# A change to a kernel

A Trainium2 kernel in raw Bass. Each change is traced through the code before it is run; then its result is given, and at the end why.

## The inputs

From the reference program:

~~~python
D_MODEL = 2048
BATCH = 1
SEQ = 256
DEPTH = 1
CHUNK = 64
N_MIXERS = 4
CONV_KERNEL = 31
LN_EPS = 1e-5
RWKV_HEAD_DIM = 64
RWKV_HEADS = D_MODEL // RWKV_HEAD_DIM
DECAY_LORA = 96
AAA_LORA = 96
GATE_LORA = 256
GN_EPS = 64e-5
SHORT_KERNEL = 3
FOX_HEAD_DIM = 128
FOX_HEADS = D_MODEL // FOX_HEAD_DIM
Q_BLOCK = 128
D_FF = 4 * D_MODEL
RMS_EPS = 1e-6
D_MIX = D_MODEL
D_POOL = D_MIX // 2
POOL_WINDOWS = (2, 4, 8, 16)
N_POOL_GROUPS = len(POOL_WINDOWS)
POOL_GROUP = D_POOL // N_POOL_GROUPS
D_ATTN = D_MIX - D_POOL
N_HEADS = 8
HEAD_DIM = D_ATTN // N_HEADS
IDX_HEADS = 16
IDX_DIM = 64
INDEXER_SCALE = (IDX_HEADS * IDX_DIM) ** -0.5
MAX_TOPK = 256
N_BUCKETS = 32
MAX_DISTANCE = 128
PEER_HEADS = 8
PEER_KEYS = 128
N_EXPERTS = PEER_KEYS * PEER_KEYS
PEER_QDIM = 256
PEER_HALF = PEER_QDIM // 2
PEER_TOPK = 16
PEER_CHUNK = 128
ALPHA = (2 * DEPTH) ** 0.25
BETA = (8 * DEPTH) ** -0.25
NEG_INF = -1e30
D_IN = sum(SPLIT_SIZES)
_drawn_inputs = setup_inputs
def setup_inputs(seed=0):
    out = dict(first_inputs(seed))
    for name, value in second_inputs(seed + 1).items():
        if name != "x":
            out[name + "_2"] = value
    return out
def setup_inputs(seed=0):
    import zlib
    import numpy as np
    out = dict(_drawn_inputs(seed))
    spreads = {}
    factors = {'norm1_g': 3.041,
     'cc_b_in': 3.117,
     'cc_ln_g': 2.944,
     'cc_ln_b': 3.298,
     'ln2_b_2': 2.79,
     'norm2_g': 3.358,
     'cc_dw_b': 3.354,
     'cc_b_out': 3.996}
    for name, (base, spread) in spreads.items():
        noise = np.random.default_rng([zlib.crc32(name.encode()), seed]).standard_normal(out[name].shape)
        drawn = base * np.exp(spread * noise) if base else spread * noise
        out[name] = __import__('jax').numpy.asarray(drawn.astype(out[name].dtype))
    for name, factor in factors.items():
        out[name] = (out[name] * factor).astype(out[name].dtype)
    return out
~~~

## The kernel

This version passes the check below. Parts that the changes do not touch are left out, as marked.

~~~python
from contextlib import ExitStack
import concourse.bass as bass
from concourse import mybir
F32 = mybir.dt.float32
F32R = mybir.dt.float32r
U32 = mybir.dt.uint32
ACT = mybir.ActivationFunctionType
ALU = mybir.AluOpType
AX = mybir.AxisListType.X
P = 128
TOK = 256
NT = TOK // P
D = 2048
KT = D // P
D_FF = 4 * D
TAPS = 31
PAD = TAPS - 1
PE_TAPS, LAST_TAPS = 2, 11
CONV_STEPS = 2 * (TAPS - PE_TAPS + 2)
LAST_STEPS = 2 * (TAPS - LAST_TAPS + 1)
LN_EPS, RMS_EPS = 1e-5, 1e-6
ALPHA = 2 ** 0.25
HEADS = 8
IDX_HEADS = 16
IDX_DIM = 64
IDX_SCALE = (IDX_HEADS * IDX_DIM) ** -0.5
TOPK = 64
NEG = -1e30
TAKEN = -3e38
WINDOWS = (2, 4, 8, 16)
BUCKETS = 32
PEER_HEADS = 8
PEER_TOPK = 16
KEYS = 128
SLOTS = PEER_HEADS * PEER_TOPK
RING = 8
DENSE = 1344
CUTS = (0, 512, 1024, DENSE)
PIECES = len(CUTS) - 1
EARLY = CUTS[2]
REST = D - DENSE
V_SLOTS = 5
V_ROWS = 6
G_IN, G_OUT, G_MLP, G_PROJ, G_MIX, G_QRY, G_END = 0, 8, 12, 44, 54, 58, 62
SUBS = 8
PARTS = 4
PART = TOK // 2 // PARTS
HALF = SLOTS // 2
SHARE = HALF // PARTS
PART_ROWS = ("s0 s1 s2 s3 r0 r1 r2 r3 " * 2
             + "s0 s1 s2 s3 x1 x2 r2 r3 " * 2
             + "s0 s1 s2 s3 x1 x2 x3 s0 s1 s2 s3 x1 x2 x3 x4 s0 "
# ... lines 53 to 59 stand in the diff
C_ID, C_ONE, C_IOTA, C_CAUSAL, C_CNT, C_HOT, C_ALPHA, C_END = 0, 128, 256, 384, 896, 1920, 2304, 2432
V_N1, V_N2, V_FIN, V_BV, V_BG, V_DWB, V_LNG, V_LNB, V_BOUT, V_L1G, V_L1B, V_PSC, V_END = (
    0, 16, 32, 48, 64, 80, 96, 112, 128, 144, 160, 176, 184)
PROJ_ORDER = (8, 9, 0, 1, 4, 5, 2, 3, 6, 7)
CHOSEN = ((0, 0, 0), (0, 0, 1), (0, 1), (0, 2), (1, 0, 0), (1, 0, 1), (0, 3), (1, 1), (1, 2), (1, 3))
SCORED = ((0, 0, 0), (1, 0, 0), (0, 0, 1), (1, 0, 1), (0, 1), (1, 1), (0, 2), (1, 2), (0, 3), (1, 3))
def build(nc, a, out):
    with ExitStack() as ctx:
        def sem(name):
            return ctx.enter_context(nc.semaphore(name))
        def at(name, offset, shape, dtype=F32):
            return nc.alloc_sbuf_tensor_at(name, [shape[0], *shape[1:]], dtype, offset=offset)
        KB = 1024
        base = (nc.sbuf_base + 63) // 64 * 64
        o_x, o_t, o_ah, o_al = base, base + 16 * KB, base + 32 * KB, base + 48 * KB
        o_raw, o_hi, o_lo = base + 64 * KB, base + 96 * KB, base + 112 * KB
        o_z = base + 128 * KB
        o_c = o_z + 64 * KB
        X = at("X", o_x, [P, KT, TOK])
        T = at("T", o_t, [P, KT, TOK])
        fold = T[:, KT - 4:KT]
        A = at("A", o_ah, [P, 2, KT, TOK], F32R)
        assert o_al == o_ah + KT * TOK * 4
        A_hi, A_lo = A[:, 0], A[:, 1]
        raw = at("raw", o_raw, [P, 4, 4, 512])
        w_hi = at("w_hi", o_hi, [P, 4, 2, 512], F32R)
        w_lo = at("w_lo", o_lo, [P, 4, 2, 512], F32R)
        cst = at("cst", o_c, [P, C_END])
        o = o_c + C_END * 4
        VT = at("VT", o, [P, V_END]); o += V_END * 4
        dwT = at("dwT", o, [P, KT, 32]); o += KT * 32 * 4
        mean_sb = at("mean_sb", o, [P, TOK]); o += TOK * 4
        root = at("root", o, [P, TOK]); o += TOK * 4
        rstd = at("rstd", o, [P, TOK]); o += TOK * 4
        rb = at("rb", o, [BUCKETS, HEADS]); o += 64
        warm = at("warm", o, [P, 8]); o += 64
        assert o <= nc.sbuf_usable_end, (o, nc.sbuf_usable_end)
        ident = cst[:, C_ID:C_ID + P]
        ones = cst[:, C_ONE:C_ONE + P]
        alpha_id = cst[:, C_ALPHA:C_ALPHA + P]
        xnat = at("xnat", o_z + 16 * KB, [P, NT, D])
        xsc = at("xsc", o_z + 32 * KB, [P, NT, D])
        dwn = at("dwn", o_z + 56 * KB, [P, D // 4])
        vecs = at("vecs", o_al + 8 * KB, [P, 2, P])
        rbB = at("rbB", o_z + 44 * KB, [BUCKETS, HEADS, P])
        xstat = at("xstat", o_al + 13 * KB, [P, NT, 8])
        brow = at("brow", o_z + 32 * KB, [P, HEADS, 384])
        Z = at("Z", o_z, [P, KT, TOK])
        B = at("B", o_z + 16 * KB, [P, 2, KT, TOK], F32R)
        B_hi, B_lo = B[:, 0], B[:, 1]
        upad = at("upad", o_z + 48 * KB, [P, 2, PAD + TOK])
        sig = at("sig", o_z + 51 * KB, [P, 2, TOK])
        diag = at("diag", o_z + 53 * KB, [P, 2, LAST_TAPS, P])
        relu = at("relu", o_z + 48 * KB, [P, 4, TOK])
        sq = at("sq", o_z + 52 * KB, [P, 4, TOK])
        tile_sum = at("tile_sum", o_z + 56 * KB, [P, TOK])
        rstd2 = at("rstd2", o_z + 57 * KB, [P, TOK])
        xsq = at("xsq", o_z + 58 * KB, [P, 4, TOK])
        proj = at("proj", o_z, [P, 40, TOK])
        wt = at("wt", o_z + 48 * KB, [P, KT, IDX_DIM + IDX_HEADS])
        twice = at("twice", o_z + 54 * KB, [IDX_DIM, 2, IDX_DIM])
        kw = at("kw", o_z + 55 * KB, [IDX_DIM + IDX_HEADS, TOK])
        BT = at("BT", o_z + 40 * KB, [P, HEADS, TOK])
        kidx = at("kidx", o_z + 58 * KB, [P, TOK])
        widx = at("widx", o_z + 59 * KB, [P, NT, IDX_HEADS])
        score = at("score", o_z + 59 * KB + 256, [P, TOK])
        work = at("work", o_z + 60 * KB + 256, [P, TOK])
        keep = at("keep", o_z + 61 * KB + 256, [P, NT, TOK])
        top8 = at("top8", o_z + 63 * KB + 256, [P, 8])
        stat = at("stat", o_z + 63 * KB + 512, [P, 2, HEADS])
        shift = at("shift", o_z + 62 * KB, [P, 2, TOK])
        mix_sum = at("mix_sum", o_z + 56 * KB, [P, TOK])
        L = (at("L0", o_z + 32 * KB, [P, HEADS, P]), at("L1", o_z + 48 * KB, [P, HEADS, TOK]))
        pT = (at("pT0", o_z + 36 * KB, [P, HEADS, P]), at("pT1", o_t, [P, 2 * HEADS, P]))
        poolw = at("poolw", o_t, [P, 4, 2, 256])
        pbuf = at("pbuf", o_t + 8 * KB, [P, 2, 2, 16 + TOK])
        vnat = at("vnat", o_t + 8 * KB, [P, NT, HEADS * P])
        qh = at("qh", o_z, [P, KT // 2, TOK])
        wq_spare = (at("wq_t", o_t, [P, 8, 512]), at("wq_z1", o_z + 8 * KB, [P, 4, 512]), at("wq_z2", o_z + 24 * KB, [P, 4, 512]))
        def query_weight(g, k):
# ... lines 140 to 160 left out
        eid = at("eid", o, [P, NT, SLOTS], U32); o += KB
        o_gate = o
        gate = at("gate", o, [P, NT, SLOTS]); o += KB
        dots = at("dots", o, [P, NT, SLOTS]); o += KB
        gelu = at("gelu", o, [P, NT, SLOTS]); o += KB
        coef = at("coef", o, [P, NT, SLOTS]); o += KB
        eijs = at("eijs", o, [P, NT, 2, SLOTS]); o += 2 * KB
# ... lines 168 to 184 left out
        part_coef = at("part_coef", o_z + 16 * KB - 512, [P, SLOTS])
# ... lines 186 to 219 left out
        bank = [psum(f"bank{m}") for m in range(4)]
# ... lines 221 to 231 left out
        consts_in, cst2_in, rows_in = sems("consts_in", "cst2_in", "rows_in")
# ... lines 233 to 252 left out
        subk_in, subT_ps, subT_ok, hn_ps, hn_ok = sems("subk_in", "subT_ps", "subT_ok", "hn_ps", "hn_ok")
# ... lines 254 to 270 left out
        turned_ps, turned_ok, pe_dot_ps, pe_dot_ok = cst2_in, brow_out, rows_in, consts_in
        TURNED_PS, TURNED_OK, PE_DOT_PS, PE_DOT_OK = 16, 16, 32, 16 * 11
        rowT = at("rowT", o_t, [P, 2, D])
        turn_banks = (bank[0], bank[1], bank[3], misc[0])
        def pe_dot(n):
            return (bank[2], misc[1], misc[2], misc[3])[(n - len(PE_ROWS)) % 4][:, 0:P]
# ... lines 277 to 298 left out
        def _(sp):
# ... lines 300 to 360 left out
            sp.wait_ge(row_used, RING + NT * SLOTS)
# ... lines 362 to 375 left out
        def _(pool):
# ... lines 377 to 398 left out
            def gather(table, t, first, n):
                with pool.Fori(0, n // (2 * RING)) as r:
                    for half in range(2):
                        nc.gpsimd.tensor_copy(ering[:, half, :],
                                              eid[:, t, bass.ds((2 * r + half) * RING + first % SLOTS, RING)]
# ... lines 404 to 411 left out
            def shared_rounds(first, n):
                for N in range(first, first + n):
                    nc.gpsimd.tensor_copy(ering[:, N % 2, :], eid[:, 0, N * RING:N * RING + RING]).then_inc(ering_ok, 1)
                    pool.wait_ge(ering_ok, N + 1)
                    for j in range(RING):
                        pool.wait_ge(row_used, N * RING + j + 1)
                        if (N - 1, j) in PE_ROWS:
                            pool.wait_ge(turned_ps, TURNED_PS + 4 * (PE_ROWS.index((N - 1, j)) + 1))
# ... lines 420 to 422 left out
            for t in range(NT):
                pool.wait_ge(bank_done[3], G_END if t else G_QRY)
                for h in range(2):
                    pool.wait_ge(eid_ok, CHOSEN.index((t, 0, h)) + 1)
                    gather(a["peer_u"][0], t, t * SLOTS + h * SLOTS // 8, SLOTS // 8)
                for g in range(1, 2 if t else 4):
# ... lines 429 to 431 left out
                    else:
                        gather(a["peer_u"][0], t, t * SLOTS + g * SLOTS // 4, SLOTS // 4)
            pool.wait_ge(eid_ok, len(CHOSEN) + 1)
            for n, name in enumerate(PART_ROWS):
                N = SLOTS + HALF + n
# ... lines 437 to 446 left out
                pool.wait_ge(row_used, RING + max([N - RING] + [SLOTS + HALF + m for m in before]) + 1)
# ... lines 448 to 458 left out
            def value_experts(Q, half, t):
                nc.gpsimd.tensor_copy(ering[:, half, :], eid[:, t, bass.ds((Q - t * (SLOTS // RING)) * RING, RING)]
                                      ).then_inc(vring_ok, 1)
                pool.wait_ge(vring_ok, Q + 1)
            V_FIRST = NT * SLOTS // RING
            pool.wait_ge(row_used, RING + NT * SLOTS)
            value_experts(0, 0, 0)
            value_rows(V_FIRST, 0, 0, V_ROWS)
            pool.wait_ge(mat_ok, 2 + 2 * SLOTS // 4)
# ... lines 468 to 470 left out
            pairs = SLOTS // RING // 2
# ... lines 472 to 477 left out
        def _(pe):
# ... lines 479 to 761 left out
                    pe.wait_ge(bank_free[3], G_QRY + 2)
                score(misc[t], t, 0, 2)
            def second_head():
                pe.wait_ge(bank_free[0], G_QRY + 2)
                pe.wait_ge(bank_free[1], G_QRY + 2)
                pe.wait_ge(hn_ok, 4)
                for t in range(NT):
                    score(misc[2 + t], t, 2, 2)
            def key_scores(g):
                def work():
                    pe.wait_ge(bank_free[3], G_QRY + g + 2)
                    pe.wait_ge(hn_ok, 4)
                    if g != 2:
                        pe.wait_ge(key_ok, SCORED.index((1, g - 2) if g == 3 else (1, 0, 1)) + 1)
                    for t in range(NT):
                        score(misc[2 * (g % 2) + t], t, 4 * g, 4)
                return work
            def head_0_queries(t):
                banks = (bank[0], bank[1]) if t == 0 else (bank[2], bank[3])
                for m in range(2):
                    pe.wait_ge(bank_free[2 * t + m], G_QRY + 1)
                for k in range(KT):
                    if t and k == 4:
                        first_head(0)
                    pe.wait_ge(n_out["ln1"], k + 1)
                    pe.wait_ge(raw_in[k // 4], (G_QRY + 9) * 16)
                    for m in range(2):
                        last = nc.tensor.matmul(banks[m][:, 0:P], raw[:, k // 4, k % 4, m * P:(m + 1) * P],
                                                X[:, k, t * P:(t + 1) * P], start=(k == 0), stop=(k == KT - 1))
                        if k == KT - 1:
                            last.then_inc(bank_done[2 + m] if t else fq_ps, 1)
            def head_1_queries(m):
                pe.wait_ge(fq_ok, FQ_OK + m + 1)
                for k in range(KT):
                    last = nc.tensor.matmul(bank[m][:, 0:TOK], raw[:, k // 4, k % 4, (2 + m) * P:(3 + m) * P], X[:, k, :],
                                            start=(k == 0), stop=(k == KT - 1))
                    if m == 1 and k % 2 and k < KT - 1:
                        last.then_inc(sub_used, 1)
                last.then_inc(bank_done[m], 1)
            def queries(g, hooks):
                for s in range(SUBS):
                    if s in hooks:
                        hooks[s]()
                    if g % 2 == 0:
                        pe.wait_ge(raw_in[s // 2], (G_QRY + 10) * 16)
                    elif s == 0:
                        pe.wait_ge(wq_t_in, 16 + 16 * (g // 2 + 1))
                    elif s == 4:
                        pe.wait_ge(wq_z_in, 64 + 32 * (g // 2 + 1))
                    for m in range(4):
                        if s == 0:
                            pe.wait_ge(bank_free[m], G_QRY + g + 1)
                        for k in range(2):
                            kt = 2 * s + k
                            last = nc.tensor.matmul(bank[m][:, 0:TOK],
                                                    query_weight(g, kt)[:, m * P:(m + 1) * P],
                                                    X[:, kt, :], start=(kt == 0), stop=(kt == KT - 1))
                        if s == SUBS - 1:
                            last.then_inc(bank_done[m], 1)
            subkeys_turned()
            head_0_queries(0)
            head_0_queries(1)
            first_head(1)
            head_1_queries(0)
            pe.wait_ge(key_ok, SCORED.index((1, 0, 0)) + 1)
            tokens_turned(0)
            head_1_queries(1)
            second_head()
            queries(1, {})
            for g in range(2, 4):
                queries(g, {2: key_scores(g - 1)})
            key_scores(3)()
            tokens_turned(4)
            pe.sem_inc(quad_ps, 2)
            pe.sem_inc(piece_used, 2 * PIECES)
            def turn_keys(t):
                pe.wait_ge(eid_ok, CHOSEN.index((t, 3)) + 1)
                for k in range(2):
                    last = nc.tensor.transpose(misc[t][:, k * P:(k + 1) * P], eijs[:, t, k, :], ident)
                last.then_inc(keyT_ps, 1)
# ... lines 842 to 848 stand in the diff
                    last = nc.tensor.matmul(acc[t][c][:, 0:CUTS[c + 1] - CUTS[c]], alpha_id,
                                            hnat[:, t, CUTS[c]:CUTS[c + 1]], start=True, stop=False)
                last.then_inc(alpha_ps, 1)
            def part_tokens(q):
                for c in range(4):
                    pe.wait_ge(hn_ok, 9 + max(4 * q + c - 1, 0))
                    nc.tensor.matmul((bank[2], misc[1])[c % 2][:], pick[:, q, :], hnat[:, 1, 512 * c:512 * c + 512],
                                     start=True, stop=True).then_inc(hn_ps, 1)
            def to_parts(src, at_col, n):
                pe.wait_ge(half_ok, n)
                for q in range(PARTS):
                    last = nc.tensor.matmul(bank[3][:, at_col + q * HALF:at_col + (q + 1) * HALF], pick[:, q, :], src,
                                            start=True, stop=True)
                last.then_inc(half_ps, 1)
            def part_weights(q):
                pe.wait_ge(coef_ok, 3 + q)
                pe.wait_ge(mat_ok, 2 + min(TOK // 2 // 4 + q * PART // 4, EARLY_STEPS + 1))
                nc.tensor.matmul(misc[2][:, 0:PART], coef[:, 1, :], ident[:, q * PART:(q + 1) * PART], start=True, stop=False)
                nc.tensor.matmul(misc[2][:, 0:PART], part_coef[:], stack[:], start=False, stop=True).then_inc(coefT_ps, 1)
            def quads(first, rounds):
                with pe.Fori(first, first + rounds) as r:
                    for h in range(2):
                        q = 2 * r + h
                        if 2 * first < EARLY_STEPS:
                            pe.wait_ge(oh_ok, 13 * q + 13)
                        else:
                            pe.wait_ge(oh_ok, 5 * q + (8 * EARLY_STEPS + 5))
                        pe.wait_ge(mat_ok, q + 1)
                        for i in range(4):
                            last = nc.tensor.matmul(misc[2 + h][:, i * P:(i + 1) * P], hot[:, h, 1, i, :],
                                                    hot[:, h, 0, i, :], start=True, stop=True)
                        last.then_inc(quad_ps, 1)
            def row_turned(n):
                r, j = PE_ROWS[n]
                pe.wait_ge(row_in[j], 16 * r + 16)
                for c in range(4):
                    if n:
                        pe.wait_ge(turned_ok, TURNED_OK + 4 * (n - 1) + c + 1)
                    for i in range(4):
                        d = slice((4 * c + i) * P, (4 * c + i + 1) * P)
                        last = nc.tensor.transpose(turn_banks[c][:, i * P:(i + 1) * P], row(0, j)[:, d], ident)
                    last.then_inc(turned_ps, 1)
            def row_dots(n):
                if n >= 4:
                    r, j = PE_ROWS[n - 4]
                    pe.wait_ge(row_used, RING + (r + 1) * RING + j + 1)
                for k in range(KT):
                    if k % 4 == 0:
                        pe.wait_ge(turned_ok, TURNED_OK + 4 * n + k // 4 + 1)
                    last = nc.tensor.matmul(pe_dot(n), rowT[:, n % 2, k * P:(k + 1) * P], X[:, k, 0:P],
                                            start=(k == 0), stop=(k == KT - 1))
                last.then_inc(pe_dot_ps, 1)
            for m in range(4):
                pe.wait_ge(bank_free[m], G_END + 1)
            pe.wait_ge(hn_ok, 8)
            for n, (r, j) in enumerate(PE_ROWS):
                row_turned(n)
                row_dots(n)
            pe.wait_ge(turned_ok, TURNED_OK + 4 * len(PE_ROWS))
            turn_keys(0)
            pe.wait_ge(row_used, RING + (SLOTS // RING - 1) * RING)
            part_tokens(0)
            pe.wait_ge(key_neg_ok, 1)
            alpha_tokens(0)
            turn_weights()
            quads(0, 8)
            to_parts(eid_half[:], 0, 1)
            quads(8, 8)
            to_parts(gate[:, 1, HALF:SLOTS], 256, 2)
            pe.wait_ge(hn_ok, 13)
            turn_keys(1)
            pe.wait_ge(keyT_ok, 1)
            part_tokens(1)
            for q in range(2):
                part_weights(q)
                part_tokens(2 + q)
                if q:
                    pe.wait_ge(half_ok, 3)
                    pe.wait_ge(hn_ok, 9 + 4 * PARTS)
                    alpha_tokens(1)
# ... lines 929 to 935 left out
            pe.wait_ge(mat_ok, 2 + 2 * SLOTS // 4)
# ... lines 937 to 958 left out
        def _(act):
# ... lines 960 to 1277 left out
            for g in range(1, 4):
                if g > 1:
                    group_scores(g - 1)
                for m in range(4):
                    query_out(g, m)
            group_scores(3)
            tokens_out(4)
            def hot_quad(t, r, h):
                q, first = 2 * r + (h + 32 * t), 8 * r + 4 * h
                act.wait_ge(quad_ps, q + 1)
                act.sem_inc(passed, 1)
                for k in range(2):
                    for i in range(4):
                        nc.scalar.activation(hot[:, h, k, i, :], cst[:, C_IOTA:C_IOTA + KEYS], ACT.Abs,
                                             bias=neg_key[:, k, bass.ds(first + i, 1)]).then_inc(oh_ok, 1)
                act.wait_ge(oh_ok, 13 * q + 8)
                act.sem_inc(passed, 1)
                nc.scalar.activation(hot[:, h], hot[:, h], ACT.Relu, bias=cst[:, C_IOTA + 1:C_IOTA + 2], scale=-2.0
                                     ).then_inc(oh_ok, 1)
                act.wait_ge(oh_ok, 13 * q + 9)
                act.sem_inc(passed, 1)
                for i in range(4):
                    nc.scalar.activation(hot[:, h, 0, i, :], hot[:, h, 0, i, :], ACT.Copy,
                                         scale=coefT[:, t, bass.ds(first + i, 1)]).then_inc(oh_ok, 1)
            def weights_out(t, q, r, h):
                act.wait_ge(quad_ps, 2 * r + (h + 8 * q + 32 * t + 3))
                act.sem_inc(passed, 1)
                nc.scalar.copy(wmat[:, t * PARTS + q, :, bass.ds(8 * r + 4 * h, 4)].rearrange("p i n -> p n i"),
                               misc[2 + h][:].rearrange("p (n i) -> p n i", n=4)).then_inc(mat_ok, 1)
            def part_quads(t, q, more):
                with act.Fori(0, 4 if more else 3) as r:
                    for h in range(2):
                        weights_out(t, q, r, h)
                        hot_quad(t, r + (4 * q + 1), h)
                if not more:
                    for h in range(2):
                        weights_out(t, q, 3, h)
            def weigh(t, first, end):
                act.wait_ge(row_used, RING + SLOTS * t + end)
                nc.scalar.activation(gelu[:, t, first:end], dots[:, t, first:end], ACT.Gelu).then_inc(gelu_ok, 1)
            def part_gelu(q):
                weigh(1, HALF + q * SHARE, HALF + (q + 1) * SHARE)
            def part_coefT(q):
                act.wait_ge(coefT_ps, 2 + q)
                nc.scalar.copy(coefT[:, 1, q * PART:(q + 1) * PART], misc[2][:, 0:PART]).then_inc(coefT_ok, 1)
            def part_tokens_out(q):
                for c in range(4):
                    act.wait_ge(hn_ps, 8 + 4 * q + c + 1)
                    nc.scalar.copy(hpart[q % 2][:, 512 * c:512 * c + 512], (bank[2], misc[1])[c % 2][:]).then_inc(hn_ok, 1)
            def keys_out(t):
                act.wait_ge(keyT_ps, t + 1)
                nc.scalar.mul(neg_key[:], misc[t][:, 0:2 * P].rearrange("p (s n) -> p s n", s=2), -1.0).then_inc(key_neg_ok, 1)
                if t:
                    nc.scalar.copy(keyT[:], misc[t][:, 0:2 * P].rearrange("p (s n) -> p s n", s=2)).then_inc(keyT_ok, 1)
                act.wait_ge(key_neg_ok, t + 1)
            def soft(t):
                act.wait_ge(gcen_ok, t + 1)
                nc.scalar.activation(gate[:, t, :], gate[:, t, :], ACT.Exp).then_inc(gexp_ok, 1)
            def value_high(i, cols):
                if cols.start == 0:
                    act.wait_ge(v_in[i % V_SLOTS], 16 * (i // V_SLOTS) + 32)
                    act.wait_ge(piece_used, PIECES * i + 2)
                nc.scalar.copy(v_hi[i % 2][:, cols], v_raw[:, i % V_SLOTS, cols]).then_inc(vhi_ok, 1)
            def weights_high(i):
                act.wait_ge(piece_used, PIECES * i + 3)
                nc.scalar.copy(g_hi[:, i % 2].rearrange("p t (q n) -> p (t q) n", q=PARTS), wmat[:, :, i, :]).then_inc(ghi_ok, 1)
            def row_turned_out(n):
                if n >= 2:
                    act.wait_ge(pe_dot_ps, PE_DOT_PS + n - 1)
                for c in range(4):
                    act.wait_ge(turned_ps, TURNED_PS + 4 * n + c + 1)
                    nc.scalar.copy(rowT[:, n % 2, 512 * c:512 * c + 512], turn_banks[c][:]).then_inc(turned_ok, 1)
            for n, (r, j) in enumerate(PE_ROWS):
                if (r, j) == (SOFT_AT, 3):
                    act.wait_ge(eid_ok, CHOSEN.index((0, 3)) + 1)
                    nc.scalar.copy(pick[:].rearrange("p q (b n) -> p q b n", b=PARTS),
                                   ident.rearrange("p (q n) -> p q n", q=PARTS)
                                   .unsqueeze(2).broadcast_to([P, PARTS, PARTS, PART])).then_inc(hn_ok, 1)
                    soft(0)
                    load_table(ACT.Gelu, 6)
# ... lines 1358 to 1364 stand in the diff
            act.sem_inc(mat_ok, 2)
            act.wait_ge(coefT_ok, 1)
            for h in range(2):
                hot_quad(0, 0, h)
            for q in range(3):
                part_quads(0, q, True)
            soft(1)
            load_table(ACT.Gelu, 4)
            part_quads(0, 3, False)
            keys_out(1)
            weigh(1, 0, HALF)
            act.wait_ge(eid_ok, len(CHOSEN))
            part_tokens_out(1)
            for q in range(2):
                part_gelu(q)
                part_coefT(q)
                part_tokens_out(2 + q)
                act.wait_ge(coefT_ok, 2 + q)
                for h in range(2):
                    hot_quad(1, 4 * q, h)
                part_quads(1, q, False)
            part_gelu(2)
            early, late = slice(0, EARLY), slice(EARLY, DENSE)
            act.wait_ge(row_used, RING + last_use("x2") + 1)
            value_high(0, early)
            value_high(0, late)
            part_coefT(2)
            part_gelu(3)
            for h in range(2):
                weights_out(1, 2, 0, h)
            part_coefT(3)
            for q in range(2, 4):
                with act.Fori(1 if q == 2 else 0, 4) as r:
                    for h in range(2):
                        weights_out(1, q, r, h)
            act.wait_ge(mat_ok, 2 + 2 * SLOTS // 4)
            weights_high(0)
            for i in range(1, 4):
                value_high(i, early)
                weights_high(i)
                value_high(i, late)
            act.wait_ge(coefT_ps, 2 + PARTS)
            nc.scalar.copy(coef[:, 1, :], misc[3][:, 0:P]).then_inc(coefT_ok, 1)
            for i in range(4, KEYS):
                value_high(i, early)
                weights_high(i)
                value_high(i, late)
            load_table(ACT.Sqrt, 5)
            for t in range(NT):
                act.wait_ge(var_ok, t + 1)
                nc.scalar.activation(fstat[:, t, 3:4], fstat[:, t, 2:3], ACT.Sqrt).then_inc(rt_ok, 1)
        @block.vector
        def _(dve):
            step = Steps(dve, dve_step)
            V = nc.vector
            def over_tiles(tile, n):
                return tile.unsqueeze(1).broadcast_to([P, n, tile.shape[1]])
            def normalise(n, src, sums, pair, scaled, low):
                def less_rest(c):
                    first, end = CHUNKS[c]
                    tiles = src[:, first:end, :]
                    step(V.tensor_tensor(tiles, tiles, over_tiles(pair[:, 0, :], end - first), ALU.add))
                dve.wait_ge(n_meansb[n], 3)
                less_rest(0)
                dve.wait_ge(n_var[n], 1)
                V.scalar_tensor_tensor(rstd[:], sums[:, 0:TOK], LN_EPS, pair[:, 1, :], ALU.add, ALU.subtract
                                       ).then_inc(n_eps[n], 1)
                less_rest(1)
                dve.wait_ge(n_root[n], 1)
                step(V.reciprocal(rstd[:], root[:]))
                scaled(0)
                scaled(1)
                for c in range(2, len(CHUNKS)):
                    less_rest(c)
                    low(c - 2)
                    scaled(c)
                for c in range(len(CHUNKS) - 2, len(CHUNKS)):
                    low(c)
            def reciprocal_root(n, ps, eps, done):
                dve.wait_ge(done, 1)
# ... lines 1445 to 1764 left out
            def heads_of(g, head):
                return (1, 2 * g + sum(head)) if head else (2, 2 * g)
# ... lines 1767 to 1819 left out
            rounds = SLOTS // RING
            def pe_row_dot(n, done):
                r, j = PE_ROWS[n]
# ... lines 1823 to 1826 left out
            def expert_dots(t, first, n, j_first=0, j_end=RING):
                for r in range(first, first + n):
                    N = r + t * rounds
                    for j in range(j_first, j_end):
                        if t == 0 and (r - 1, j) in PE_ROWS:
                            pe_row_dot(PE_ROWS.index((r - 1, j)), (row_used, 1) if (r, j) in PE_ROWS else (pe_dot_ok, 1))
                        elif t == 0 and (r, j) in PE_ROWS:
                            dve.wait_ge(row_used, RING + r * RING + j)
                            dve.sem_inc(row_used, 1)
                        if t == 0 and (r, j) in PE_ROWS:
# ... lines 1837 to 1843 left out
            def part_dots(q, first, n):
                dve.wait_ge(hn_ok, 9 + 4 * (q + 1))
                for i in range(q * SHARE + first, q * SHARE + first + n):
                    N = SLOTS + HALF + i
# ... lines 1848 to 1851 left out
            def membership():
                step(V.tensor_reduce(member[:], ident.rearrange("p (b n) -> p b n", b=PARTS), AX, ALU.add), hold=False)
                step(V.tensor_reduce(stack[:], ident.rearrange("p (b n) -> p n b", b=PARTS), AX, ALU.add), hold=False)
                step(V.memset(coef[:, 1, HALF:SLOTS], 0.0), hold=False)
                step(V.memset(part_coef[:], 0.0))
                V.tensor_scalar(rest[:], hnat[:, :, DENSE:D], ALPHA, None, ALU.mult).then_inc(rest_ok, 1)
            def experts_to_parts():
                step(V.scalar_tensor_tensor(eid_half[:], eijs[:, 1, 0, HALF:SLOTS], float(KEYS), eijs[:, 1, 1, HALF:SLOTS],
# ... lines 1860 to 1889 left out
            def part_coefficients(q):
# ... lines 1891 to 1893 left out
                V.tensor_tensor(part_coef[:, HALF:SLOTS].rearrange("p (b s) -> p b s", b=PARTS), part_gate[:, q],
# ... lines 1895 to 1904 left out
            def gathered(n):
                j, N, t = n % RING, NT * rounds + n // RING, n // SLOTS
                dve.wait_ge(row_in[j], 16 * N + 16)
                dve.wait_ge(row_used, N * RING + (RING + j))
                V.scalar_tensor_tensor(rest[:, t, :], vrow[j], coef[:, t, n % SLOTS:n % SLOTS + 1],
# ... lines 1910 to 1931 left out
            coefficients(0, SLOTS)
# ... lines 1933 to 2001 left out
            dve.wait_ge(row_used, (NT + 2) * (SLOTS // RING) * RING + RING)
# ... lines 2003 to 2051 left out
~~~

## The check

Each version is built for the chip and then run in the instruction-level simulator with its race detector on. The run must end, and the outputs must be finite and agree with the reference within bounds. A version can fail by a data race, a semaphore race, a deadlock, NaN or inf, wrong values, a read of memory that it has not written, or a refusal by the build. The simulator fills memory that was never written with NaN and refuses most reads of bytes that still belong to an earlier tile.

## Change 1, to the kernel above

~~~diff
--- before.py
+++ after.py
@@ -53,7 +53,8 @@
              + "s1 s2 s3 x1 x2 x3 x4 s0 s1 s2 s3 x1 x3 x4 s0 s1").split()
 EARLY_STEPS = TOK // 2 // 4 + 2 * PART // 4
 SOFT_AT = 10
-PE_ROWS = [(r, j) for r in range(4, SLOTS // RING - 1) for j in (3, 5, 7) if (r, j) != (4, 3) and (j != 5 or r in (6, 8, 10, 12))]
+PE_ROWS = [(r, j) for r in range(4, SLOTS // RING - 1) for j in (3, 5, 7) if (r, j) not in ((4, 3), (4, 5), (14, 5))]
+PE_LATE = sum((r + 1, j) not in PE_ROWS for r, j in PE_ROWS)
 SHIFT_TILES = 12
 TO_MEAN = -KT / SHIFT_TILES
 CHUNKS = ((0, 2), (2, 4), (4, 8), (8, 12), (12, 16))
@@ -842,7 +843,7 @@
             acc = ((bank[0], bank[1], misc[0]), (bank[2], bank[3], misc[1]))
             def turn_weights():
                 pe.wait_ge(coef_ok, 1)
-                pe.wait_ge(pe_dot_ok, PE_DOT_OK + 2)
+                pe.wait_ge(pe_dot_ok, PE_DOT_OK + PE_LATE)
                 nc.tensor.transpose(misc[2][:, 0:P], coef[:, 0, :], ident).then_inc(coefT_ps, 1)
             def alpha_tokens(t):
                 for c in range(PIECES):
@@ -1358,7 +1359,7 @@
                 row_turned_out(n)
             keys_out(0)
             part_tokens_out(0)
-            act.wait_ge(pe_dot_ok, PE_DOT_OK + 2)
+            act.wait_ge(pe_dot_ok, PE_DOT_OK + PE_LATE)
             weigh(0, 0, SLOTS)
             act.wait_ge(coefT_ps, 1)
             nc.scalar.copy(coefT[:, 0, :], misc[2][:, 0:P]).then_inc(coefT_ok, 1)
~~~

### Trace

1. Hunk by hunk.
 - Hunk 1 rewrites `PE_ROWS` (which expert rows of token tile 0 go through TensorE) and adds `PE_LATE`. It touches ring slot 5, `turned_ps`, `turned_ok`, `pe_dot_ps`, `pe_dot_ok`, `row_used`, and through `len(PE_ROWS)` the bank rotation in `pe_dot`.
 - Hunk 2 alters the `pe_dot_ok` wait in `turn_weights`, before the write of `misc[2]`.
 - Hunk 3 makes the same change in the scalar queue, before `weigh(0, 0, SLOTS)`.

2. Membership. `SLOTS // RING` is 16, so r runs 4..14. Before: j=3 r 5..14 (10), j=5 r 6,8,10,12 (4), j=7 r 4..14 (11), 25 rows. After: j=5 r 5..13 (9), 30 rows. The order starts (4,7),(5,3),(5,5),(5,7),(6,3) and ends (13,3)=25,(13,5)=26,(13,7)=27,(14,3)=28,(14,7)=29. `PE_LATE` counts rows without successor: (13,5),(14,3),(14,7), so 3. It stands at module level beside `PE_ROWS`, so the name resolves.

3. Can 179 be reached? `(row_used, 1) if (r, j) in PE_ROWS else (pe_dot_ok, 1)` gives `pe_dot_ok` increments at (14,5), (15,3), (15,7): exactly 3. The old list gave 6 (four j=5 singletons plus two) against a wait for 2; there the ordering rested on `row_used` and `coef_ok`. The new wait covers every increment.

4. Does `row_used` stay contiguous? At (5,5), with (4,5) absent, the `elif` waits for `RING + 45` and increments. At (6,5)..(13,5) `pe_row_dot` supplies the single `row_used` increment. At (14,5) its increment goes to `pe_dot_ok`, and the row takes the ordinary branch, as (15,3) did before. That branch's body is left out, but its use is not new. One count per row holds.

5. May slot 5 be overwritten while TensorE still reads it? Gathering (N,5) waits `row_used >= N*8+6`, and for (N-1,5) in the list also `turned_ps >= 16 + 4*(index+1)`. For N=6: index 2, value 28, which is reached after the four groups of transposes of row 2. For N=14: index 26, value 124. `row_turned` first waits `row_in[5] >= 16*r+16`. Closed by the `turned_ps` wait.

6. Bank rotation. (n-30)%4: n=0 misc[2], n=1 misc[3], n=2 bank[2], n=3 misc[1], n=4 misc[2]. Before, n=0 was misc[3] and misc[2] came at n=3. Is misc[2] free that early? `key_scores(3)` wrote misc[2] for t=0 and misc[3] for t=1, before `tokens_turned(4)`. The guard is `pe.wait_ge(hn_ok, 8)`; on the scalar queue `group_scores(3)` precedes `tokens_out(4)`. Their bodies are left out; misc[2] is likely released no later than misc[3], which the first row used already. bank[2] and misc[1] now come one row later.

7. Reuse of a bank four rows on: `row_dots(n)` waits `RING + (r+1)*RING + j + 1` for row n-4. n=5, (6,5), waits for (5,3), consumed at (6,3). n=7, (7,3), waits for (5,7), consumed at (6,7). n=29 waits for (13,3), consumed at (14,3). n=30 does not exist. For row 26, nothing later rotates; see step 9.

8. Deadlock? TensorE at (r,5) needs DVE at (r,3); DVE there needs only the product of (r-1,3). At (r,7) TensorE needs DVE past (r,5), which needs (r-1,5). Gathering (N,7) needs the transposes of (N-1,7), behind the products of (N-1,5), which wait for (N-2,3) consumed at (N-1,3). Every edge points to an earlier row. The scalar queue's `rowT` wait looks two rows back, also earlier. `(SOFT_AT, 3)` = (10,3) is still listed; its product is first needed at (11,3), as before, and the new (9,5) lies ahead of it.

9. The tail. `part_tokens(0)` writes bank[2] and misc[1], last held by row 26 (13,5) and row 27 (13,7), after `row_used >= 128`, that is all rounds through 14. Row 26 is read at (14,5) and then the ordinary row there counts; row 27 at (14,7). The Trainium skill's PSUM page gives VectorE a strict FIFO queue, so the (14,5) bank read precedes the later count. `turn_weights` writes misc[2] (row 28) after `coef_ok` and all three late increments; misc[3] (row 29) is first written by `quads`, behind it on TensorE.

10. The remaining counts: `turned_ok` ends at 16+120=136 by both `row_turned_out` and `TURNED_OK + 4 * len(PE_ROWS)`; `pe_dot_ps` at 62. All come from the list. No operand shape changes.

11. Riskiest access: row 0's product into misc[2], closed by `pe.wait_ge(hn_ok, 8)` as far as the printed lines show. No printed line breaks an order, so a pass is the forecast; the residue is the hidden vector lines.

Verdict before the run: it passes the check (chance of passing: 85 in 100).

### Result

The version passed the check. It also gave the right result on a Trainium2 chip.

## Why change 1 passed

A near version failed with a data race:

~~~text
PsumBankConflict: PSUM bank conflict (core 0): DVE READ(misc1) and the earlier PE WRITE(misc1) both use PSUM bank 5, partitions 0-31, and nothing orders them: the earlier instruction is PE instruction #10226 and engine DVE is only synchronized with PE instructions through #10158.
Prior Instruction I-8801 :  PE Matmult wait:S[hn_ok]>=9 out=[dt.float32@misc1_set:[[512, 128], [1, 512]]] in=[dt.float32@hnat_105_set+2560:[[4096, 128], [1, 512]], dt.float32@pick_131_set:[[512, 128], [1, 128]]] start_tensor_calc=True stop_tensor_calc=True tile_size=(128, 128) tile_position=(0, 0)  update:S[hn_ps]++1
[cut]
~~~

From that version to this one:

~~~diff
--- before.py
+++ after.py
@@ -54,5 +54,6 @@
 EARLY_STEPS = TOK // 2 // 4 + 2 * PART // 4
 SOFT_AT = 10
-PE_ROWS = [(r, j) for r in range(4, SLOTS // RING - 1) for j in (3, 5, 7) if (r, j) not in ((4, 3), (4, 5))]
+PE_ROWS = [(r, j) for r in range(4, SLOTS // RING - 1) for j in (3, 5, 7) if (r, j) not in ((4, 3), (4, 5), (14, 5))]
+PE_LATE = sum((r + 1, j) not in PE_ROWS for r, j in PE_ROWS)
 SHIFT_TILES = 12
 TO_MEAN = -KT / SHIFT_TILES
@@ -843,5 +844,5 @@
             def turn_weights():
                 pe.wait_ge(coef_ok, 1)
-                pe.wait_ge(pe_dot_ok, PE_DOT_OK + 2)
+                pe.wait_ge(pe_dot_ok, PE_DOT_OK + PE_LATE)
                 nc.tensor.transpose(misc[2][:, 0:P], coef[:, 0, :], ident).then_inc(coefT_ps, 1)
             def alpha_tokens(t):
@@ -1359,5 +1360,5 @@
             keys_out(0)
             part_tokens_out(0)
-            act.wait_ge(pe_dot_ok, PE_DOT_OK + 2)
+            act.wait_ge(pe_dot_ok, PE_DOT_OK + PE_LATE)
             weigh(0, 0, SLOTS)
             act.wait_ge(coefT_ps, 1)
~~~

The weakest place is the end of the row list, where `part_tokens(0)` writes bank[2] and misc[1] after only `pe.wait_ge(row_used, RING + (SLOTS // RING - 1) * RING)`, a wait for 128 that covers VectorE rounds through 14. Any product read in round 15 must therefore sit elsewhere.

`pe_dot(n)` rotates by `n - len(PE_ROWS)`. With 30 rows, (13,5) and (13,7) take bank[2] and misc[1] and are read at (14,5) and (14,7), within that wait. (14,3) and (14,7) take misc[2] and misc[3], read in round 15; `turn_weights` waits for all three late reads through `PE_LATE`.

The near list kept (14,5), giving 31 rows. (14,3) then fell at n=28, hence misc[1], and was read at (15,3), past the wait. The message's PE write waits `hn_ok` >= 9, reads hnat at +2560 (token tile 1, c=1) and targets misc1: it is `part_tokens(0)`. Rows 29 and 30 take 32 TensorE instructions each, `turn_keys(0)` two, and the write is the second matmul of `part_tokens(0)`; 68 before #10226 is #10158, the last matmul of (14,3), so VectorE's read is that of (14,3). Dropping (14,5) in `PE_ROWS` removes the conflict. Its `+ 2` wait would also have missed one of three late reads (not run alone).

The rule, no two engines in one PSUM bank and quadrant unordered, is the PSUM skill page's and the message's.

The trace in hindsight. Step 9 decided it: it places rows 26 to 29 in their banks and sets the tail's 128 wait against the rounds in which VectorE reads them. Step 3 supplies the three late increments. The counts hold: 30 rows, `PE_LATE` 3, 179, 28 and 124, 136 and 62.

Step 4 leaned on the omitted ordinary branch, and step 6 on the omitted `group_scores` and `tokens_out` bodies for misc[2] being free at row 0. The simulator found no conflict in either place, and the chip gave the right result.

To carry over. When the length of a list sets a bank rotation counted from its end, recompute which bank each of the last entries gets, and check that the next writer's wait covers the read of that entry.
